# A change to a kernel

A Trainium2 kernel in raw Bass. Each change is traced through the code before it is run; then its result is given, and at the end why.

## The inputs

From the reference program:

~~~python
D_MODEL = 1024
BATCH = 1
SEQ = 512
DEPTH = 2
CTX_LEN = 256
GRID_W = 64
D_MIX = D_MODEL
D_CONV = D_MIX // 2
CONV_WIDTH = 31
H_MLSTM = 4
D_MLSTM = D_MIX - D_CONV
HD_MLSTM = D_MLSTM // H_MLSTM
MLSTM_CHUNK = 64
N_GATES = 4
EVEN_IN = 2 * D_CONV + 4 * D_MLSTM + N_GATES * H_MLSTM
D_POOL = D_MIX // 4
POOL_WINDOWS = (2, 4, 8, 16)
POOL_GROUP = D_POOL // len(POOL_WINDOWS)
HEAD_DIM = 128
N_Q_HEADS = (D_MIX - D_POOL) // HEAD_DIM
N_KV_HEADS = 2
Q_PER_KV = N_Q_HEADS // N_KV_HEADS
D_Q = N_Q_HEADS * HEAD_DIM
D_KV = N_KV_HEADS * HEAD_DIM
ODD_IN = D_POOL + D_Q + 2 * D_KV
Q_BLOCK = 128
ROPE_THETA = 10000.0
D_FF = 256 * ((8 * D_MODEL // 3 + 255) // 256)
FFN_CONV_WIDTH = 3
N_EVEN = (DEPTH + 1) // 2
N_ODD = DEPTH // 2
EPS = 1e-6
ADA_STD = 0.5
kernel_name = 'hybrid_conv_mlstm_pool_gqa_dit_block'
~~~

The reference program's inputs, by name, type and shape:

~~~text
x: float32 [1, 512, 1024]
c: float32 [1, 1024]
ctx: float32 [1, 256, 1024]
c_ctx: float32 [1024]
ada_w: float32 [2, 1024, 6144]
ada_b: float32 [2, 6144]
mix_pre_g: float32 [2, 1024]
mix_post_g: float32 [2, 1024]
ffn_pre_g: float32 [2, 1024]
ffn_post_g: float32 [2, 1024]
ffn_w_in: float32 [2, 1024, 5632]
ffn_conv_w: float32 [2, 3, 2816]
ffn_w_out: float32 [2, 2816, 1024]
even_w_in: float32 [1, 1024, 3088]
even_w_out: float32 [1, 1024, 1024]
conv_dw_w: float32 [1, 31, 512]
conv_ln_g: float32 [1, 512]
conv_ln_b: float32 [1, 512]
mlstm_gate_b: float32 [1, 4, 4]
mlstm_norm_g: float32 [1, 512]
odd_w_in: float32 [1, 1024, 1536]
odd_w_out: float32 [1, 1024, 1024]
pool_w: float32 [1, 4, 64, 64]
pool_scale: float32 [1, 256]
q_norm_g: float32 [1, 128]
k_norm_g: float32 [1, 128]
~~~

## The kernel

This version passes the check below. Parts that the changes do not touch are left out, as marked.

~~~python
from collections import namedtuple
from contextlib import ExitStack
import numpy as np
import concourse.bass as bass
from concourse import mybir
F32 = mybir.dt.float32
F32R = mybir.dt.float32r
ALU = mybir.AluOpType
ACT = mybir.ActivationFunctionType
AX = mybir.AxisListType
P = 128
D = 1024
KD = D // P
LAT = 512
CTX = 256
T = LAT + CTX
NT = T // P
NL = LAT // P
# ... lines 19 to 22 left out
HEADS = 4
HD = 128
GATE_COL = 3072
VW = HD + 1
N_VECTORS = 19
N_Q, N_KV = 6, 2
WINDOWS = (2, 4, 8, 16)
FFN_GROUPS = (8, 8, 6)
SEGS = {T: ((0, LAT), (LAT, T)), LAT: ((0, LAT),)}
HALF = TAPS // 2
# ... lines 33 to 43 left out
        self.eng, self.sem, self.count, self.reg, self.per, self.first = eng, sem, 0, None, 0, 0
    def done(self, ins):
        self.count += 1
        ins.then_inc(self.sem, 1)
        return self.value()
    def value(self):
        return self.count if self.reg is None else self.reg * self.per + self.count
    def wait(self, value=None):
        self.eng.wait_ge(self.sem, self.value() if value is None else value)
    def loop(self, reg, per):
        self.reg, self.per, self.first = reg, per, self.count
# ... lines 55 to 66 left out
        for g, size in enumerate(FFN_GROUPS):
# ... lines 68 to 76 left out
    for name, nt, ktiles in (("out0", NT, KD), ("down00", NT, 8), ("down01", NT, 8), ("down02", NT, 6),
                             ("out1", NL, KD), ("down10", NL, 8), ("down11", NL, 8), ("down12", NL, 6)):
# ... lines 79 to 87 left out
Chunk = namedtuple("Chunk", "vectors seq per_seq cols per_cols")
# ... lines 89 to 93 left out
EVEN = [Chunk((0, 1), q, 0, 4 + q, 0) for q in range(2)]
# ... lines 95 to 103 stand in the diff
        if s < NL:
# ... lines 105 to 113 left out
FIRST_TOUCH = [x[0] for x in TOUCHES]
# ... lines 115 to 121 stand in the diff
    U, G, N_GRANULES = plan()
    TOK = token_stages()
    ctx = ExitStack()
    with ctx:
        used = {}
        def sem(name):
            if name not in used:
                used[name] = ctx.enter_context(nc.semaphore(name))
            return used[name]
        base = (nc.sbuf_base + 31) // 32 * 32
        top = nc.sbuf_usable_end
        at = [base]
        def place(name, shape, dt=F32, offset=None):
            size = int(np.prod(shape[1:])) * (2 if dt == mybir.dt.bfloat16 else 4)
            if offset is None:
                offset = at[0]
                at[0] += (size + 31) // 32 * 32
                assert at[0] <= top, (name, at[0] - top)
            assert offset + size <= top, name
            return nc.alloc_sbuf_tensor_at(name, shape, dt, offset=offset)
        x = place("x", [P, NT, D])
        H0 = at[0]
        h_hi = place("h_hi", [P, KD, T], F32R)
        h_lo = place("h_lo", [P, KD, T], F32R)
        RAW = at[0]
        raw = place("raw", [P, 2, 4, 256])
        W_HI = at[0]
# ... lines 149 to 154 stand in the diff
        vec1 = place("vec1", [P, 84])
# ... lines 156 to 161 left out
        ysq = small[:, 36:48].rearrange("p (j q) -> p j q", q=2)
# ... lines 163 to 172 stand in the diff
        v_tok = place("v_tok", [P, NT, HEADS, VW], offset=A0 + 49152)
        EP0 = A0 + 49152 + 12384
# ... lines 175 to 180 left out
        ln_root = place("ln_root", [P, T], offset=ADA + 2048)
# ... lines 182 to 193 stand in the diff
        SCR = A0 + 73728
# ... lines 195 to 203 left out
        ada_0 = place("ada_0", [P, 6, KD, 2 * P], offset=A0)
# ... lines 205 to 215 stand in the diff
        rope = place("rope", [P, 2, LAT], offset=A0 + 28672)
# ... lines 217 to 230 left out
        acc = ctx.enter_context(nc.psum_tensor("acc", [P, 2, 2, 2 * 512], F32))
# ... lines 232 to 236 left out
        raw_full = [sem("raw_full0"), sem("raw_full1")]
        high, low = sem("w_high"), sem("w_low")
        unit_done = sem("unit_done")
        set_free = [sem("set0_free"), sem("set1_free")]
        ada_full = [sem(f"ada_full{q}") for q in range(4)]
        ada_used, ada_out = sem("ada_used"), sem("ada_out")
        adam_full = [sem("adam_full0"), sem("adam_full1")]
        adam_used = sem("adam_used")
        h_ready, h0_ready = sem("h_ready"), sem("h0_ready")
# ... lines 246 to 250 left out
        xt_full, xt_taken, cols_used, cols_taken = (sem(n) for n in ("xt_full", "xt_taken", "cols_used", "cols_taken"))
        gates_set, gates_out, gates_in = sem("gates_set"), sem("gates_out"), sem("gates_in")
        def psum_free(eng, u, i=0):
            eng.wait_ge(set_free[u % 2], u // 2 + 1 + i)
        def psum_full(eng, u, i=0):
            eng.wait_ge(unit_done, u + 1 + 2 * i)
        def psum_read(eng, u, i=0):
            eng.wait_ge(set_free[u % 2], u // 2 + 2 + i)
# ... lines 259 to 261 left out
        w_even_out = a["even_w_out"][0].rearrange("(k p) n -> p k n", p=P)
        w_odd = a["odd_w_in"][0].rearrange("(k p) n -> p k n", p=P)
        w_odd_out = a["odd_w_out"][0].rearrange("(k p) n -> p k n", p=P)
# ... lines 265 to 270 stand in the diff
            s_ = (U["turned"] + j // 3) % 2
# ... lines 272 to 299 left out
        def granule_used(eng, name, m):
            t = TOK[name]
            a, g = divmod(m, t.half)
            if g < t.half - 1:
                eng.wait_ge(part_used, t.granules + a * (t.half - 1) + g + 1)
            else:
                tiles_full(eng, name, a, t.nt - 1)
# ... lines 307 to 310 left out
        def load(sp, n, src, i=0):
            sp.wait_ge(low, n + 3 + 4 * i)
            kt = src.shape[1]
            sp.dma_start(raw[:, n % 2, 0:kt, :], src).then_inc(raw_full[n % 2], 16)
        def load_unit(sp, n, w, col, i=0):
            for part in range(2):
                load(sp, n + part, w[:, 4 * part:4 * part + 4, bass.ds(col, 256)], i)
        def load_token(sp, name, w, first, k):
            n, half = G[name] + k, TOK[name].half
# ... lines 320 to 326 stand in the diff
                sp.dma_start(ada_w[:, part], w_ada[l][:, 2 * part:2 * part + 2, bass.ds(cols * 512, 512)]
                             ).then_inc(ada_full[part], 16)
        @block.sync
        def _(sp):
# ... lines 331 to 397 left out
            def gates_everywhere(row, dst, streams):
                for s in range(streams):
                    sp.dma_start(dst[:, s, :], g_dram[row + s].partition_broadcast(P)).then_inc(gates_in, 16)
            def load_beside(name, w, first, order):
                seq, l, cols = BESIDE[name]
                for what, k in order:
                    if what == "k":
# ... lines 405 to 418 stand in the diff
                    for j in range(2):
                        load_unit(sp, G["in1"] + 2 * j, w, 256 * j)
                    sp.wait_ge(unit_done, U["in1"])
# ... lines 422 to 497 left out
        def ada_columns(pe, u, i, c, of):
# ... lines 499 to 504 left out
            return last
        def beside_columns(pe, name, e):
            pe.wait_ge(ada_used, 4 * (BESIDE[name][0] + e) + 8)
# ... lines 508 to 514 stand in the diff
            s = u % 2
            psum_free(pe, u, i)
            for part in range(2):
                slot = (n + part) % 4
                pe.wait_ge(low, n + part + 5 + 4 * i)
# ... lines 520 to 533 left out
        def first_products(pe, u, n, rhs, segs, ready, between):
            for e, (t0, t1) in enumerate(segs):
                for x in range(2):
# ... lines 537 to 539 left out
                    for part in range(2):
                        m_ = n + 2 * x + part
                        if not e:
                            pe.wait_ge(low, m_ + 5)
                        if not x and not part:
                            ready(e)
                        for kk in range(4):
# ... lines 547 to 554 stand in the diff
                    between(2 * e + x)
        def turn(pe, name, j):
            q = TOK[name].chain + j
            pe.wait_ge(xn_ready, NT + q + 1)
            if j >= 2:
                pe.wait_ge(t_ready, KD + q - 1)
                pe.wait_ge(t_other, q - 1)
# ... lines 562 to 580 stand in the diff
                        if j >= 2:
                            pe.wait_ge(tile_free, t.tiles + (j - 2 if j < 4 else nt + j - 2) + 1)
                        if j == 1 and name in BESIDE:
                            pe.wait_ge(cols_taken, list(BESIDE).index(name) + 1)
                        for g in range(half):
# ... lines 586 to 590 left out
                            if g == half - 1:
                                last.then_inc(unit_done if j == nt - 1 else tile_full, 1)
# ... lines 593 to 596 left out
# ... lines 597 to 607 stand in the diff
                            pe.wait_ge(cols_taken, list(BESIDE).index(name) + 1)
                        last = step(a, g, j)
                        if g == half - 1:
# ... lines 611 to 618 stand in the diff
                pass
            def transpose(dst, src, rows_=P):
                return nc.tensor.transpose(dst, src, ident[0:rows_, 0:rows_])
# ... lines 622 to 698 left out
            def weigh(hd, q):
                for e, (d, t0, t1) in STEPS[q]:
                    pe.wait_ge(sem("p_ready"), 16 * hd + e + 1)
                    for t in range(t0 // P, t1 // P):
                        b, c = divmod(6 * d + t, 3)
                        dst = acc[:, 0, b // 2, (b % 2) * 512 + c * VW:(b % 2) * 512 + (c + 1) * VW]
                        last = nc.tensor.matmul(dst, probs[e % 4][:, t * P - t0:t * P - t0 + P], v_tok[:, ORDER[q], hd, :],
                                                start=(q, d, t) == FIRST_TOUCH[b], stop=(q, d, t) == LAST_TOUCH[b],
                                                skip_group_check=True)
                    last.then_inc(sem("p_used"), 1)
# ... lines 709 to 719 left out
            for z, (kind, hd, q) in enumerate(ITEMS):
# ... lines 721 to 728 left out
                        pe.wait_ge(sem("merged_ready"), of + 1)
# ... lines 730 to 737 left out
                else:
# ... lines 739 to 748 stand in the diff
                        pe.wait_ge(sem("sums_taken_rev"), hd)
                    weigh(*pending)
                pending = (hd, q) if kind == "S" else None
                if not z:
                    spread_sums(lambda t, t0, t1, c: ln_sq[t][:, t0:t1], 1, lambda t: pe.wait_ge(sem("ln_sq_ready"), t + 1)
                                ).then_inc(sem("ln_var"), 1)
                    psum_free(pe, U["mlstm"] + 1)
# ... lines 756 to 761 stand in the diff
                segs, nt = SEGS[tokens], tokens // P
                for g, off, count, chunks in SEGMENTS[l]:
# ... lines 764 to 775 left out
                    if off + count == FFN_GROUPS[g] // 2:
# ... lines 777 to 783 stand in the diff
# ... lines 784 to 888 left out
        def _(act):
            sa = Steps(act, sem("act_step"))
            mods_flat = mods[:, :, :, :, :].rearrange("p l c k s -> p l (c k) s")
            def take_high(n, i=0):
# ... lines 893 to 899 stand in the diff
# ... lines 900 to 948 left out
            def edge(name, l, comp):
# ... lines 950 to 966 stand in the diff
# ... lines 967 to 975 left out
# ... lines 976 to 984 stand in the diff
# ... lines 985 to 1105 left out
            def conv_silu(first):
                for t in (first, first + 1):
                    act.wait_ge(sem("conv_normed"), t + 1)
                    for (t0, t1), c in conv_segs:
                        last = nc.scalar.activation(conv_u[:, t, c:c + t1 - t0], conv_u[:, t, c:c + t1 - t0], ACT.Silu,
                                                    bias=vec0[:, 84 + t:85 + t], scale=vec0[:, 80 + t:81 + t])
                    sa.done(last)
            def conv_high(t):
                sa.wait()
                for (t0, t1), c in conv_segs:
                    last = nc.scalar.activation(h_hi[:, t, t0:t1], conv_u[:, t, c:c + t1 - t0], ACT.Copy)
                last.then_inc(sem("conv_high"), 1)
            def finish(hd):
                act.wait_ge(sem("h_summed"), hd + 1)
                for j in range(NT):
                    if hd and not j:
                        act.wait_ge(sem("hss_ready"), hd)
                    last = nc.scalar.activation(sq_junk[:, j, :], h_tok[:, j, :], ACT.Square, accum_out=hss[:, 0, j:j + 1])
                last.then_inc(sem("hss_ready"), 1)
                act.wait_ge(sem("hss_recip"), hd + 1)
# ... lines 1126 to 1132 stand in the diff
                for e, (d, t0, t1) in STEPS[q][first:end]:
# ... lines 1134 to 1139 left out
            for kind, hd, q in ITEMS:
                if kind == "S":
# ... lines 1142 to 1144 left out
                    if (hd, q) == (0, 1):
# ... lines 1146 to 1167 stand in the diff
                act.wait_ge(sem("pads_zero"), l + 1)
# ... lines 1169 to 1174 stand in the diff
                            take_ada(1, u, chunks[0], i)
# ... lines 1176 to 1182 stand in the diff
# ... lines 1183 to 1261 left out
        def _(dve):
            sd = Steps(dve, sem("dve_step"))
# ... lines 1264 to 1274 stand in the diff
                        w, scale = ada_w[:, k // 2, k % 2, :], cond[:, k, x_:x_ + 1]
                        if not k:
                            ins = nc.vector.tensor_scalar(of[e], w, scale, None, ALU.mult)
                        else:
                            if k % 2 == 0:
                                dve.wait_ge(ada_used, used(k - 1))
                            else:
                                sd.wait(sd.value() - (nv - 1))
                            ins = nc.vector.scalar_tensor_tensor(of[e], w, scale, of[e], ALU.mult, ALU.add)
                        if k % 2 and e == nv - 1:
                            ins.then_inc(ada_used, 1)
                        else:
                            sd.done(ins)
# ... lines 1288 to 1294 stand in the diff
            def gain_scale(l, comp, col, streams=2):
                for s in range(streams):
                    last = nc.vector.scalar_tensor_tensor(mods[:, l, comp, :, s], mods[:, l, comp, :, s], 1.0,
                                                          (vec1 if l else vec0)[:, col:col + KD], ALU.add, ALU.mult)
                return last
            def gain_gate(l, comp, col, streams=2):
                for s in range(streams):
                    last = vt(mods[:, l, comp, :, s], mods[:, l, comp, :, s], (vec1 if l else vec0)[:, col:col + KD], ALU.mult)
                return last
# ... lines 1304 to 1322 left out
            def summed(name, g, a, j):
# ... lines 1324 to 1333 left out
                else:
                    ins = nc.vector.tensor_copy(dst, src)
                if a and j == t.nt - 1:
# ... lines 1337 to 1363 stand in the diff
                    for m in range(t.half - 1):
# ... lines 1365 to 1370 left out
            def edge(name, l, comp, rows_in):
# ... lines 1372 to 1374 left out
                def normed(j):
                    q = t.chain + j
                    dve.wait_ge(x_new, q + 1)
# ... lines 1378 to 1388 stand in the diff
                    for j in range(nt):
# ... lines 1390 to 1396 stand in the diff
                            normed(j - 1)
# ... lines 1398 to 1420 left out
                if not mixer:
# ... lines 1422 to 1429 stand in the diff
            nc.vector.memset(ones[:, :], 1.0).then_inc(sem("ones_set"), 1)
# ... lines 1431 to 1548 left out
            def conv_normed(t):
# ... lines 1550 to 1554 left out
                last.then_inc(sem("conv_normed"), 1)
            def conv_low(t):
                dve.wait_ge(sem("conv_high"), t + 1)
                for (t0, t1), c in conv_segs:
                    last = vt(h_lo[:, t, t0:t1], conv_u[:, t, c:c + t1 - t0], h_hi[:, t, t0:t1].bitcast(F32), ALU.subtract)
# ... lines 1560 to 1566 stand in the diff
            def weighted(z, hd, q, first, end):
                nonlocal masked
                for e, (d, t0, t1) in STEPS[q][first:end]:
# ... lines 1570 to 1577 left out
                    nc.vector.scalar_tensor_tensor(p_, acc[:, 1, z % 2, t0:t1], scale, p_, ALU.mult, ALU.mult
# ... lines 1579 to 1584 stand in the diff
                                                           gcols[:, 2 + d, :, hd + 4 * d].rearrange("p (b c) -> p b c", b=2),
                                                           ALU.mult, ALU.max))
                sd.wait()
                vt(den[:, 1, 2:4, :], sums[1], den[:, 0, 2:4, :], ALU.max).then_inc(sem("den_read"), 1)
# ... lines 1589 to 1594 left out
                    dve.wait_ge(sem("merged_ready"), hd)
                nc.vector.tensor_tensor(h_tok[:, :, :].rearrange("p (b c) t -> p b c t", b=2), head_sums_of(0),
                                        w_[:, 0:NT].rearrange("p (b c) -> p b c", b=2).unsqueeze(3).to_broadcast([P, 2, 3, HD]),
                                        ALU.mult).then_inc(sem("sums_taken_fwd"), 1)
            def reverse_sums(hd):
                dve.wait_ge(sem("sums_taken_rev"), hd + 1)
                dve.wait_ge(sem("sums_taken_fwd"), hd + 1)
                for t in range(NT):
# ... lines 1603 to 1628 stand in the diff
                    conv_inverse(256 * (q - 2))
                if (hd, q) == (0, 1):
                    unit_low(28)
# ... lines 1632 to 1660 stand in the diff
                    last = nc.vector.memset(gpad[:, :, c:c + 1], 0.0)
                last.then_inc(sem("pads_zero"), 1)
                for g, off, count, chunks in SEGMENTS[l]:
                    tile, pair = sum(FFN_GROUPS[:g]) + 2 * off, FT // 2 * l + sum(FFN_GROUPS[:g]) // 2 + off
                    with turns(dve, count) as i:
                        sd.loop(i, 5 + 4 * len(chunks or ()))
                        u, n = U[f"up{l}{g}"] + 2 * off, G[f"up{l}{g}"] + 4 * off
                        if chunks:
# ... lines 1669 to 1674 stand in the diff
# ... lines 1675 to 1677 left out
                                for (t0, t1), c0 in segs:
# ... lines 1679 to 1682 left out
                                    else:
                                        ins = nc.vector.tensor_scalar(dst, src, c, None, ALU.mult)
                                if w == 2 and m:
# ... lines 1686 to 1692 stand in the diff
                        if chunks:
                            dve.wait_ge(ada_out, TAKEN[chunks] + 2 + 2 * i)
                        k = bass.ds(2 * i + 2 * off, 2)
                        hid_ = hid[:, k, 0:tokens]
                        vt(hid_, hid_, acc[:, u % 2, :, 0:tokens], ALU.mult).then_inc(set_free[u % 2], 1)
# ... lines 1698 to 1791 left out
            def head_low(hd):
                dve.wait_ge(sem("o_high"), hd + 1)
                c = (hd % 2) * 512
                vt(h_lo[:, 2 + hd, 0:LAT], acc[:, 1, 1, c:c + 512], h_hi[:, 2 + hd, 0:LAT].bitcast(F32), ALU.subtract
                   ).then_inc(h_ready, 1)
# ... lines 1797 to 1878 left out
# ... lines 1879 to 1885 stand in the diff
# ... lines 1886 to 1891 left out
~~~

## The check

Each version is built for the chip and then run in the instruction-level simulator with its race detector on. The run must end, and the outputs must be finite and agree with the reference within bounds. A version can fail by a data race, a semaphore race, a deadlock, NaN or inf, wrong values, a read of memory that it has not written, or a refusal by the build. The simulator fills memory that was never written with NaN and refuses most reads of bytes that still belong to an earlier tile.

## Change 1, to the kernel above

~~~diff
--- before.py
+++ after.py
@@ -95,9 +95,12 @@
 TAKEN = {FIRST: 2, SECOND: 8, THIRD: 10, FOURTH: 16}
 BESIDE = {"out0": (2, 0, 8), "down00": (10, 0, 10)}
 SEGMENTS = (((0, 0, 1, None), (0, 1, 3, FIRST), (1, 0, 1, SECOND), (1, 1, 3, THIRD), (2, 0, 1, FOURTH), (2, 1, 2, None)),
-            tuple((g, 0, size // 2, None) for g, size in enumerate(FFN_GROUPS)))
+            ((0, 0, 1, None), (0, 1, FFN_GROUPS[0] // 2 - 1, None))
+            + tuple((g, 0, size // 2, None) for g, size in enumerate(FFN_GROUPS) if g))
 TokenStage = namedtuple("TokenStage", "nt half edge tiles granules sums squares chain")
 ORDER = (4, 5, 0, 1, 2, 3)
+def pair_of(name, g):
+    return PAIRS[name][g] if name in PAIRS else g
 def mlstm_steps():
     steps, e = [], 0
     for s in ORDER:
@@ -115,7 +118,7 @@
 LAST_TOUCH = [x[-1] for x in TOUCHES]
 ITEMS = [("S", 0, q) for q in range(6)]
 ITEMS += [("X", h - 1, 0) if q == "X" else ("S", h, q) for h in range(1, HEADS) for q in (0, 1, 2, "X", 3, 4, 5)]
-ITEMS += [("X", HEADS - 1, 0)]
+PAIRS = {"out0": (2, 0, 1, 3)}
 ADA_PARTS = {(0, 4): (0, 1), (0, 5): (2, 3)}
 ADA_PARTS |= {(h, 2): (0, 1, 2, 3) for h in (1, 2, 3)}
 def build(nc, a, out):
@@ -149,6 +152,8 @@
         w_hi = place("w_hi", [P, 4, 4, 256], F32R)
         W_LO = at[0]
         w_lo = place("w_lo", [P, 4, 4, 256], F32R)
+        W_EDGE = at[0]
+        w_edge = place("w_edge", [P, 2, 4, 256], F32R)
         ident = place("ident", [P, P])
         ones = place("ones", [P, P])
         vec0 = place("vec0", [P, 92])
@@ -163,10 +168,9 @@
         xsq, eps, gate_b, mark = small[:, 48:54], small[:, 54:55], small[:, 55:57], small[:, 57:69]
         ADA = at[0]
         ada_w = place("ada_w", [P, 4, 2, 512])
-        ada_acc = place("ada_acc", [P, 512])
         A0 = at[0]
         ARENA = top // 32 * 32 - A0
-        assert ARENA >= 83960, ARENA
+        assert ARENA >= 84000, ARENA
         qkov = place("qkov", [P, 16, T], offset=A0)
         negM = place("negM", [P, 2, 2, T], offset=A0 + 8 * T * 4)
         sig_b = place("sig_b", [P, 4, T], offset=A0 + 8 * T * 4)
@@ -182,12 +186,13 @@
         probs_3 = place("probs_3", [P, LAT], offset=U0 + 4 * U_LEN * 4)
         probs = [probs_012[:, 0, :], probs_012[:, 1, :], probs_012[:, 2, :], probs_3[:, :]]
         h_rev = place("h_rev", [P, NT, P], offset=A0 + 4 * T * 4)
-        h_tok = place("h_tok", [P, NT, P], offset=ADA + 5120)
-        merged = place("merged", [P, T], offset=ADA + 8192)
-        sq_junk = place("sq_junk", [P, NT, P], offset=ADA + 11264)
-        gcols = place("gcols", [P, 4, NT, 8], offset=ADA)
-        den = place("den", [P, 2, 4, 3], offset=ADA + 1024)
-        hss = place("hss", [P, 2, NT], offset=ADA + 1280)
+        h_tok = place("h_tok", [P, NT, P], offset=W_EDGE + 1024)
+        merged = [place(f"merged{hd}", [P, T], offset=H0 + (KD + 4 + hd) * T * 4) for hd in range(HEADS)]
+        sq_junk = place("sq_junk", [P, NT, P], offset=W_EDGE + 4096)
+        gcols = place("gcols", [P, 4, NT, 8], offset=W_EDGE)
+        den = place("den", [P, 2, 4, 3], offset=W_EDGE + 768)
+        hss = place("hss", [P, 2, NT], offset=W_EDGE + 896)
+        ada_s = place("ada_s", [P, 2, 2, 512], offset=A0 + 24576)
         hid_hi = place("hid_hi", [P, 8, T], F32R, offset=A0)
         hid_lo = place("hid_lo", [P, 8, T], F32R, offset=A0 + 24576)
         y = place("y", [P, NT, D], offset=A0 + 49152)
@@ -205,11 +210,13 @@
         xT = place("xT", [P, KD, T], offset=A0 + 49152)
         vrows = place("vrows", [P, 6, P], offset=W_LO + 3 * 4096)
         ada_m = place("ada_m", [P, 2, 4, 256], offset=RAW)
-        ada_c = place("ada_c", [P, 3, 512], offset=A0 + 36864)
-        ada_d = place("ada_d", [P, 512], offset=SCR + 8192)
+        ada_c = place("ada_c", [P, 4, 512], offset=A0 + 36864)
+        ada_acc = place("ada_acc", [P, 512], offset=SCR + 6176)
+        ada_d = place("ada_d", [P, 512], offset=SCR + 8224)
         ada_r = place("ada_r", [P, 512], offset=SCR + 8192)
-        sums_even = [[ada_acc[:, :], ada_c[:, 0, :]], [ada_c[:, 1, :], ada_c[:, 2, :]]]
+        sums_even = [[ada_c[:, 2 * q + e, :] for e in range(2)] for q in range(2)]
         sums_of = [ada_acc[:, :], ada_d[:, :]]
+        sums_beside = {"out0": [[ada_s[:, e, x_, :] for x_ in range(2)] for e in range(2)], "down00": [sums_of, sums_of]}
         inb = place("inb", [P, 8, LAT], offset=A0)
         kT = place("kT", [P, N_KV, T], offset=A0 + 16384)
         v1 = place("v1", [P, NT, N_KV * HD], offset=A0 + 22528)
@@ -265,6 +272,9 @@
         w_ffn_in = [a["ffn_w_in"][l].rearrange("(k p) n -> p k n", p=P) for l in range(2)]
         w_ffn_out = [a["ffn_w_out"][l].rearrange("(k p) n -> p k n", p=P) for l in range(2)]
         w_ada = [a["ada_w"][l].rearrange("(k p) n -> p k n", p=P) for l in range(2)]
+        early = {G["up00"], G["in1"] + 1, G["up10"]}
+        def w_of(n):
+            return (w_edge[:, 0], w_edge[:, 1]) if n in early else (w_hi[:, n % 4], w_lo[:, n % 4])
         def bank(s_, m, h):
             return acc[:, s_, m, 512 * h:512 * h + 512]
         def v_bank(j):
@@ -320,7 +330,8 @@
             a, g = divmod(k, half)
             sp.wait_ge(low, n + 3)
             sp.dma_start(raw[:, n % 2].rearrange("p (k a) c -> p k (a c)", k=2),
-                         w[:, first + 2 * g:first + 2 * g + 2, 512 * a:512 * a + 512]).then_inc(raw_full[n % 2], 16)
+                         w[:, first + 2 * pair_of(name, g):first + 2 * pair_of(name, g) + 2, 512 * a:512 * a + 512]
+                         ).then_inc(raw_full[n % 2], 16)
         def load_ada(sp, seq, l, cols, i=0, per=0):
             for part in range(4):
                 sp.wait_ge(ada_used, 4 * seq + part + 1 + 4 * per * i)
@@ -405,14 +416,16 @@
                         load_token(sp, name, w, first, k)
                     else:
                         load_ada(sp, seq + k, l, cols + k)
+            sp.wait_ge(sem("conv_normed"), 4)
+            load_beside("out0", w_even_out, 0, (("c", 0),))
             sp.wait_ge(adam_used, 8)
             load_beside("out0", w_even_out, 0, (("k", 4), ("k", 5)))
             sp.wait_ge(gates_set, 1)
             gate_rows(0, 0, 2, 2)
-            load_beside("out0", w_even_out, 0, (("c", 0), ("c", 1), ("k", 6)))
+            load_beside("out0", w_even_out, 0, (("c", 1),))
             sp.wait_ge(gates_out, 32)
             gates_everywhere(0, gates[0], 2)
-            load_beside("out0", w_even_out, 0, (("k", 7),))
+            load_beside("out0", w_even_out, 0, (("k", 6), ("k", 7)))
             for l in range(2):
                 if l:
                     w = w_odd
@@ -508,7 +521,8 @@
             for q in range(4):
                 for x_ in range(2):
                     at_ = 8 * e + 2 * q + x_
-                    last = nc.tensor.matmul(bank(1 - U[name] % 2, 1, 0)[:, at_:at_ + 1], sums_of[x_][:, q * P:(q + 1) * P],
+                    last = nc.tensor.matmul(bank(1 - U[name] % 2, 1, 0)[:, at_:at_ + 1],
+                                            sums_beside[name][e][x_][:, q * P:(q + 1) * P],
                                             ones[:, 0:1], start=True, stop=True)
             last.then_inc(cols_used, 1)
         def product(pe, u, n, rhs, ready, segs=SEGS[T], i=0, ada=None, of=None, halves=(0, 1), amid=None):
@@ -547,8 +561,8 @@
                             k = 4 * part + kk
                             for m in range(2):
                                 c = slice(m * P, (m + 1) * P)
-                                for q, (w, x_) in enumerate(((w_hi, rhs[0]), (w_hi, rhs[1]), (w_lo, rhs[0]))):
-                                    last = nc.tensor.matmul(acc[:, s, m, t0:t1], w[:, m_ % 4, kk, c], x_[:, k, t0:t1],
+                                for q, (w, x_) in enumerate(((0, rhs[0]), (0, rhs[1]), (1, rhs[0]))):
+                                    last = nc.tensor.matmul(acc[:, s, m, t0:t1], w_of(m_)[w][:, kk, c], x_[:, k, t0:t1],
                                                             start=(k == 0 and q == 0), stop=(k == KD - 1 and q == 2))
                     if e == len(segs) - 1:
                         last.then_inc(unit_done, 1)
@@ -562,19 +576,20 @@
             for k in range(KD):
                 last = nc.tensor.transpose(turned_bank(name, j, k), xn[j % 2][:, k * P:(k + 1) * P], ident[:, :])
             last.then_inc(turned, 1)
-        def token_products(pe, name, lhs, ready):
+        def token_products(pe, name, lhs, ready, freed=None, amid=None):
             t, d, n = TOK[name], U[name], G[name]
             nt, half = t.nt, t.half
             def step(a, g, j):
                 m_ = n + a * half + g
                 for kk in range(2):
-                    k = 2 * g + kk
+                    k = 2 * pair_of(name, g) + kk
                     for q, (w, x_) in enumerate(((w_hi, lhs[0]), (w_lo, lhs[0]), (w_hi, lhs[1]))):
                         last = nc.tensor.matmul(tile_bank(name, a, j), x_[:, k, j * P:(j + 1) * P],
                                                 w[:, m_ % 4, 2 * kk:2 * kk + 2, :].rearrange("p a c -> p (a c)"),
-                                                start=(k == 0 and q == 0), stop=(k == 2 * half - 1 and q == 2))
+                                                start=(g == 0 and kk == 0 and q == 0), stop=(g == half - 1 and kk == 1 and q == 2))
                 return last
-            psum_free(pe, d)
+            if not freed:
+                psum_free(pe, d)
             for a in range(2):
                 if a and t.edge:
                     for j in range(nt):
@@ -597,11 +612,14 @@
                     continue
                 for g in range(half):
                     pe.wait_ge(low, n + a * half + g + 5)
-                    ready(2 * g)
-                    ready(2 * g + 1)
+                    ready(2 * pair_of(name, g))
+                    ready(2 * pair_of(name, g) + 1)
                     for j in range(nt):
                         if not g and not a and j == 4 or not g and a and not j:
-                            psum_read(pe, d - 1)
+                            if freed:
+                                freed()
+                            else:
+                                psum_read(pe, d - 1)
                         if not g and a and j >= 2:
                             pe.wait_ge(tile_free, t.tiles + j - 1)
                         if not g and a and j == 1 and name in BESIDE:
@@ -611,8 +629,10 @@
                             last.then_inc(unit_done if a and j == nt - 1 else tile_full, 1)
                     if g < half - 1:
                         last.then_inc(part_used, 1)
-                    if not a and g % 2 and name in BESIDE:
-                        beside_columns(pe, name, g // 2)
+                    if amid and g == 1:
+                        amid()
+                    if not a and name in BESIDE and (g % 2 if not freed else g >= 2):
+                        beside_columns(pe, name, g - 2 if freed else g // 2)
         @block.tensor
         def _(pe):
             def always(k):
@@ -739,10 +759,7 @@
                     pe.wait_ge(sem("hn_ready"), hd + 1)
                     for j in range(NT):
                         last = transpose(acc[:, 1, z % 2, j * P:(j + 1) * P], h_tok[:, j, :])
-                if z < len(ITEMS) - 1:
-                    last.then_inc(sem("slot_full"), 1)
-                else:
-                    last.then_inc(unit_done, 2)
+                last.then_inc(sem("slot_full"), 1)
                 if pending:
                     if pending[1] == 0 and hd:
                         pe.wait_ge(sem("sums_taken_fwd"), hd)
@@ -756,6 +773,15 @@
                 if kind == "S":
                     for part in ADA_PARTS.get((hd, q), ()):
                         ada_part(hd, part)
+            weigh(*pending)
+            def sums_out():
+                pe.wait_ge(sem("sums_taken_fwd"), HEADS)
+                pe.wait_ge(sem("sums_taken_rev"), HEADS)
+            def last_turned():
+                pe.wait_ge(sem("hn_ready"), HEADS)
+                for j in range(NT):
+                    last = transpose(bank(0, j // 3, 0)[:, (j % 3) * P:(j % 3 + 1) * P], h_tok[:, j, :])
+                last.then_inc(unit_done, 2)
             def tile_wait(name, e):
                 pe.wait_ge(h_tile, TOK[name].chain + 2 * e + 2)
             def ffn(l, edge, tokens):
@@ -777,7 +803,8 @@
                         hid0 = sum(FFN_GROUPS[:g]) // 2 + FT // 2 * l
                         token_products(pe, f"down{l}{g}", (hid_hi, hid_lo),
                                        lambda k: pe.wait_ge(sem("hid_ready"), hid0 + k // 2 + 1))
-            token_products(pe, "out0", h, lambda k: pe.wait_ge(sem("conv_low") if k < 4 else h_ready, k % 4 + 1))
+            token_products(pe, "out0", h, lambda k: pe.wait_ge(sem("conv_low") if k < 4 else h_ready, k % 4 + 1),
+                           freed=sums_out, amid=last_turned)
             ffn(0, "out0", T)
             first_products(pe, U["in1"], G["in1"], h, [(0, 256), (256, 512)], lambda e: tile_wait("down02", e),
                            lambda e: turn(pe, "down02", NT - 2 + e) if e < 2 else None)
@@ -893,7 +920,8 @@
                 if n >= N_GRANULES:
                     return
                 act.wait_ge(raw_full[n % 2], loaded(n, i))
-                nc.scalar.activation(w_hi[:, n % 4], raw[:, n % 2], ACT.Copy).then_inc(high, 1)
+                dst = w_of(n)[0]
+                nc.scalar.activation(dst, raw[:, n % 2], ACT.Copy).then_inc(high, 1)
             def unit_high(n, i=0):
                 take_high(n, i)
                 take_high(n + 1, i)
@@ -950,17 +978,19 @@
                 t, n = TOK[name], G[name]
                 nt, half, on = t.nt, t.half, name != "down12"
                 behind = 1 if name[:3] == "out" else 2
-                for g in range(half - 1):
+                for g in range(name == "out0", half - 1):
                     granule_used(act, name, g)
                     take_high(n + g + 4)
                 for j in range(nt):
                     y_squares(name, 0, j)
                 granule_used(act, name, half - 1)
                 take_high(n + half + 3)
+                if on:
+                    take_high(n + half + 4)
                 act.wait_ge(y_eps, EDGES.index(name) + 1)
                 for j in range(nt):
                     if j == nt - 1 and on:
-                        for g in range(2):
+                        for g in range(1, half - 1):
                             granule_used(act, name, half + g)
                             take_high(n + half + g + 4)
                     y_squares(name, 1, j)
@@ -976,9 +1006,8 @@
                     if j >= behind:
                         tile_high(name, j - behind)
                 if on:
-                    for g in range(2, half):
-                        granule_used(act, name, half + g)
-                        take_high(n + half + g + 4)
+                    granule_used(act, name, 2 * half - 1)
+                    take_high(n + 2 * half + 3)
                     for j in range(nt - behind, nt):
                         tile_half(name, j, l, comp)
                         tile_high(name, j)
@@ -1126,7 +1155,7 @@
                 nc.scalar.activation(hss[:, 1, :], hss[:, 1, :], ACT.Sqrt).then_inc(sem("hss_root"), 1)
             def head_out(hd):
                 act.wait_ge(sem("merged_ready"), hd + 1)
-                nc.scalar.activation(h_hi[:, 4 + hd, :], merged[:, :], ACT.Copy).then_inc(sem("mix_high"), 1)
+                nc.scalar.activation(h_hi[:, 4 + hd, :], merged[hd][:, :], ACT.Copy).then_inc(sem("mix_high"), 1)
             def exps(hd, q, first, end):
                 if q == 0 and not first:
                     act.wait_ge(sem(f"m_in{hd % 2}"), 16 * (hd // 2 + 1))
@@ -1146,22 +1175,25 @@
                         unit_high(G["o"] + 4)
                     if q == 1 and hd:
                         finish(hd - 1)
-                        if hd >= 2:
-                            conv_silu(2 * hd - 4)
                     if q == 3 and hd:
                         head_out(hd - 1)
-                    if hd >= 2 and q in (2, 3):
-                        conv_high(2 * hd - 6 + q)
                     if q == 5:
                         if hd < HEADS - 1:
                             exps(hd + 1, 0, 0, 2)
+                        else:
+                            conv_silu(0)
                         act.wait_ge(sem("den_read"), hd + 1)
                         nc.scalar.activation(h_rev[:, :, :].rearrange("p (b c) t -> p b c t", b=2), head_sums_of(1), ACT.Copy
                                              ).then_inc(sem("sums_taken_rev"), 1)
-                        if hd == HEADS - 1:
-                            finish(hd)
-                elif hd == HEADS - 1:
-                    head_out(hd)
+            conv_high(0)
+            conv_high(1)
+            finish(HEADS - 1)
+            conv_silu(2)
+            conv_high(2)
+            conv_high(3)
+            granule_used(act, "out0", 0)
+            take_high(G["out0"] + 4)
+            head_out(HEADS - 1)
             def ffn(l, tokens):
                 segs = SEGS[tokens]
                 first_pair = FT // 2 * l
@@ -1169,6 +1201,8 @@
                 for g, off, count, chunks in SEGMENTS[l]:
                     with turns(act, count) as i:
                         u, n, pair = U[f"up{l}{g}"] + 2 * off, G[f"up{l}{g}"] + 4 * off, first_pair + sum(FFN_GROUPS[:g]) // 2 + off
+                        if n in early:
+                            take_high(n + 4)
                         psum_full(act, u, i)
                         act.wait_ge(sem("ffn_conv"), pair + 1 + i)
                         if chunks:
@@ -1176,7 +1210,9 @@
                         for (t0, t1), c in zip(segs, (G_LAT, G_CTX)):
                             last = nc.scalar.activation(gpad[:, :, c:c + t1 - t0], acc[:, u % 2, :, t0:t1], ACT.Copy)
                         last.then_inc(set_free[u % 2], 1)
-                        unit_high(n + 4, i)
+                        if n not in early:
+                            take_high(n + 4, i)
+                        take_high(n + 5, i)
                         u, n = u + 1, n + 2
                         act.wait_ge(sem("ffn_conv"), pair + 2 + i)
                         k = bass.ds(2 * i + 2 * off, 2)
@@ -1264,11 +1300,11 @@
             mods_flat = mods[:, :, :, :, :].rearrange("p l c k s -> p l (c k) s")
             def vt(out_, in0, in1, op):
                 return nc.vector.tensor_tensor(out_, in0, in1, op)
-            def ada_sums(c, of, i=0):
+            def ada_sums(c, of, i=0, first=0, end=KD):
                 seq, nv = c.seq, len(c.vectors)
                 def used(k):
                     return 4 * seq + 5 + k // 2 + 4 * c.per_seq * i
-                for k in range(KD):
+                for k in range(first, end):
                     if k % 2 == 0:
                         dve.wait_ge(ada_full[k // 2], 16 * (seq + 1) + 16 * c.per_seq * i)
                     for e, x_ in enumerate(c.vectors):
@@ -1288,7 +1324,8 @@
             def take_low(n, i=0):
                 if n < N_GRANULES:
                     dve.wait_ge(high, n + 1 + 4 * i)
-                    vt(w_lo[:, n % 4], raw[:, n % 2], w_hi[:, n % 4].bitcast(F32), ALU.subtract).then_inc(low, 1)
+                    hi, lo = w_of(n)
+                    vt(lo, raw[:, n % 2], hi.bitcast(F32), ALU.subtract).then_inc(low, 1)
             def unit_low(n, i=0):
                 take_low(n, i)
                 take_low(n + 1, i)
@@ -1337,27 +1374,28 @@
                     ins.then_inc(set_free[U[name] % 2], 1)
                 else:
                     ins.then_inc(tile_free, 1)
+            def beside_taken(name):
+                seq, l, cols = BESIDE[name]
+                of = list(BESIDE).index(name)
+                dve.wait_ge(cols_used, 2 * of + 2)
+                k = slice(4 * cols, 4 * cols + 8)
+                vt(mods_flat[:, l, k, :], bank(1 - U[name] % 2, 1, 0)[:, 0:16].rearrange("p (t s) -> p t s", s=2),
+                   (vec1 if l else vec0)[:, k].unsqueeze(2).to_broadcast([P, 8, 2]), ALU.add).then_inc(cols_taken, 1)
+                dve.wait_ge(cols_taken, of + 1)
+                if name == "out0":
+                    gain_scale(0, 4, 64)
+                else:
+                    gain_gate(0, 5, 72).then_inc(gates_set, 1)
             def first_half(name, g):
                 t, n = TOK[name], G[name]
-                if name in BESIDE:
-                    seq, l, cols = BESIDE[name]
-                    of = list(BESIDE).index(name)
                 for m in range(t.half - 1):
                     if name in BESIDE and m % 2 == 0:
                         if m:
-                            dve.wait_ge(cols_used, 2 * of + 1)
-                        ada_sums(Chunk((0, 1), seq + m // 2, 0, 0, 0), sums_of)
+                            dve.wait_ge(cols_used, 2 * list(BESIDE).index(name) + 1)
+                        ada_sums(Chunk((0, 1), BESIDE[name][0] + m // 2, 0, 0, 0), sums_of)
                     take_low(n + m + 4)
                 if name in BESIDE:
-                    dve.wait_ge(cols_used, 2 * of + 2)
-                    k = slice(4 * cols, 4 * cols + 8)
-                    vt(mods_flat[:, l, k, :], bank(1 - U[name] % 2, 1, 0)[:, 0:16].rearrange("p (t s) -> p t s", s=2),
-                       (vec1 if l else vec0)[:, k].unsqueeze(2).to_broadcast([P, 8, 2]), ALU.add).then_inc(cols_taken, 1)
-                    dve.wait_ge(cols_taken, of + 1)
-                    if name == "out0":
-                        gain_scale(0, 4, 64)
-                    else:
-                        gain_gate(0, 5, 72).then_inc(gates_set, 1)
+                    beside_taken(name)
             def token_part(name, g, a):
                 t, n = TOK[name], G[name]
                 if a:
@@ -1378,11 +1416,14 @@
                     if j >= 2:
                         dve.wait_ge(turned, q - 1)
                     x_normed(j, NT + q)
-                first_half(name, 2)
+                if name != "out0":
+                    first_half(name, 2)
                 dve.wait_ge(gates_in, rows_in)
                 for j in range(nt):
                     summed(name, 2, 0, j)
                 take_low(n + half + 3)
+                if on:
+                    take_low(n + half + 4)
                 dve.wait_ge(y_square, t.squares + nt)
                 nc.vector.tensor_scalar(ysq[:, 0:nt, 0], ysq[:, 0:nt, 0], EPS, None, ALU.add).then_inc(y_eps, 1)
                 if not mixer:
@@ -1390,7 +1431,8 @@
                         vt(y[:, j, 0:512], y[:, j, 0:512], gates[idx][:, stream(j), 0:512], ALU.mult)
                 for j in range(nt):
                     if j == nt - 1 and on:
-                        unit_low(n + half + 4)
+                        for m in range(1, half - 1):
+                            take_low(n + half + m + 4)
                     summed(name, 2, 1, j)
                     if on and not mixer:
                         if j:
@@ -1422,8 +1464,7 @@
                     nc.vector.memset(poolw[:, :, :], 0.0).then_inc(sem("poolw_zero"), 1)
                     normed(nt - 1)
                     tile_low(name, nt - 3)
-                for m in range(2, half):
-                    take_low(n + half + m + 4)
+                take_low(n + 2 * half + 3)
                 for j in range(nt - (1 if mixer else 2), nt):
                     tile_half(name, j, l, comp)
                     tile_low(name, j)
@@ -1560,7 +1601,7 @@
                 last.then_inc(sem("conv_low"), 1)
             def head_low(hd):
                 dve.wait_ge(sem("mix_high"), hd + 1)
-                vt(h_lo[:, 4 + hd, :], merged[:, :], h_hi[:, 4 + hd, :].bitcast(F32), ALU.subtract).then_inc(h_ready, 1)
+                vt(h_lo[:, 4 + hd, :], merged[hd][:, :], h_hi[:, 4 + hd, :].bitcast(F32), ALU.subtract).then_inc(h_ready, 1)
             scale = float(HD) ** -0.5
             masked = 0
             w_ = den[:, 1].rearrange("p b c -> p (b c)")
@@ -1579,6 +1620,11 @@
                                                    ).then_inc(sem("p_ready"), 1)
             def forward_sums(hd):
                 dve.wait_ge(sem("p_used"), 16 * (hd + 1))
+                if hd == HEADS - 1:
+                    dve.wait_ge(adam_used, 8)
+                    dve.wait_ge(ada_out, 2)
+                    sd.done(vt(mods_flat[:, 0, 24:32, :], acc[:, 0, 1, 944:960].rearrange("p (t s) -> p t s", s=2),
+                               vec0[:, 24:32].unsqueeze(2).to_broadcast([P, 8, 2]), ALU.add))
                 sums = [acc[:, 0, d, :].rearrange("p (b x) -> p b x", b=2)[:, :, HD:3 * VW:VW] for d in range(2)]
                 for d in (1, 0):
                     sd.done(nc.vector.scalar_tensor_tensor(den[:, 0, 2 * d:2 * d + 2, :], sums[d], -1.0,
@@ -1603,26 +1649,22 @@
                     last = nc.vector.scalar_tensor_tensor(h_tok[:, t, :], h_rev[:, t, :], w_[:, 6 + t:7 + t], h_tok[:, t, :],
                                                           ALU.mult, ALU.add)
                 last.then_inc(sem("h_summed"), 1)
-            def head_normed(hd):
+            def head_inverse(hd):
                 dve.wait_ge(sem("hss_ready"), hd + 1)
                 sd.done(nc.vector.tensor_scalar(hss[:, 1, :], hss[:, 0, :], 1.0 / HD, EPS, ALU.mult, ALU.add))
                 sd.wait()
                 nc.vector.reciprocal(hss[:, 1, :], hss[:, 1, :]).then_inc(sem("hss_recip"), 1)
+            def head_normed(hd):
                 dve.wait_ge(sem("hss_root"), hd + 1)
                 vt(h_tok[:, :, :], h_tok[:, :, :], hss[:, 1, :].unsqueeze(2).to_broadcast([P, NT, P]), ALU.mult
                    ).then_inc(sem("hn_ready"), 1)
+            beside = [Chunk((0, 1), BESIDE["out0"][0] + e, 0, 0, 0) for e in range(2)]
+            sums_e = sums_beside["out0"]
             for z, (kind, hd, q) in enumerate(ITEMS):
-                if z < len(ITEMS) - 1:
-                    dve.wait_ge(sem("slot_full"), z + 1)
-                else:
-                    psum_full(dve, U["mlstm"] + 1)
+                dve.wait_ge(sem("slot_full"), z + 1)
                 if kind == "X":
-                    if hd:
-                        dve.wait_ge(h_ready, hd)
-                    nc.vector.scalar_tensor_tensor(merged[:, :], acc[:, 1, z % 2, 0:T], vec0[:, 88 + hd:89 + hd],
+                    nc.vector.scalar_tensor_tensor(merged[hd][:, :], acc[:, 1, z % 2, 0:T], vec0[:, 88 + hd:89 + hd],
                                                    qkov[:, 12 + hd, :], ALU.mult, ALU.mult).then_inc(sem("merged_ready"), 1)
-                    if hd == HEADS - 1:
-                        head_low(hd)
                     continue
                 weighted(z, hd, q, 2 if hd and not q else 0, 4)
                 if hd == 0 and q in (2, 3, 4):
@@ -1632,29 +1674,46 @@
                 if q == 0 and hd:
                     reverse_sums(hd - 1)
                 if q == 1 and hd:
+                    head_inverse(hd - 1)
                     head_normed(hd - 1)
                 if hd == 1 and q in (2, 3, 4, 5):
                     conv_normed(q - 2)
                 if hd and q == 4:
                     head_low(hd - 1)
-                if hd >= 2 and q in (3, 4):
-                    conv_low(2 * hd - 7 + q)
+                if hd == HEADS - 1 and q in (3, 4):
+                    ada_sums(beside[0], sums_e[0], first=q - 3, end=q - 2)
                 if q == 5:
                     if hd < HEADS - 1:
                         dve.wait_ge(sem("slot_full"), z + 2)
                         weighted(z + 1, hd + 1, 0, 0, 2)
                     forward_sums(hd)
-                    if hd == HEADS - 1:
-                        reverse_sums(hd)
-                        head_normed(hd)
-            dve.wait_ge(sem("merged_ready"), HEADS)
-            dve.wait_ge(adam_used, 8)
-            dve.wait_ge(ada_out, 2)
-            vt(mods_flat[:, 0, 24:32, :], acc[:, 0, 1, 944:960].rearrange("p (t s) -> p t s", s=2),
-               vec0[:, 24:32].unsqueeze(2).to_broadcast([P, 8, 2]), ALU.add)
+            last = HEADS - 1
             gain_gate(0, 2, 56).then_inc(gates_set, 1)
+            reverse_sums(last)
+            conv_low(0)
+            conv_low(1)
+            head_inverse(last)
+            ada_sums(beside[0], sums_e[0], first=2, end=4)
+            head_normed(last)
+            ada_sums(beside[0], sums_e[0], first=4, end=6)
+            conv_low(2)
+            conv_low(3)
+            take_low(G["out0"] + 4)
+            ada_sums(beside[0], sums_e[0], first=6)
+            psum_full(dve, U["mlstm"] + 1)
+            for m in range(2):
+                c = slice(m * T // 2, (m + 1) * T // 2)
+                ins = nc.vector.scalar_tensor_tensor(merged[last][:, c], bank(0, m, 0)[:, 0:T // 2], vec0[:, 88 + last:89 + last],
+                                                     qkov[:, 12 + last, c], ALU.mult, ALU.mult)
+            ins.then_inc(sem("merged_ready"), 1)
+            ada_sums(beside[1], sums_e[1], end=2)
+            head_low(last)
+            take_low(G["out0"] + 5)
             nc.vector.tensor_copy(mark[:, 3:4], ident[:, 0:1]).then_inc(set_free[0], 1)
             nc.vector.tensor_copy(mark[:, 4:5], ident[:, 0:1]).then_inc(set_free[1], 1)
+            ada_sums(beside[1], sums_e[1], first=2)
+            take_low(G["out0"] + 6)
+            beside_taken("out0")
             def ffn(l, tokens):
                 segs = tuple(zip(SEGS[tokens], (G_LAT, G_CTX)))
                 for c in (0, LAT + 1, T + 2):
@@ -1669,6 +1728,8 @@
                             dve.wait_ge(unit_done, u + 2 * i)
                             for e in range(2):
                                 ada_sums(chunks[e], sums_of[e:], i)
+                        if n in early:
+                            take_low(n + 4)
                         psum_read(dve, u, i)
                         for w in range(3):
                             for m in range(2):
@@ -1686,7 +1747,9 @@
                                     ins.then_inc(sem("ffn_conv"), 1)
                                 else:
                                     sd.done(ins)
-                        unit_low(n + 4, i)
+                        if n not in early:
+                            take_low(n + 4, i)
+                        take_low(n + 5, i)
                         u, n = u + 1, n + 2
                         psum_full(dve, u, i)
                         dve.wait_ge(sem("ffn_silu"), pair + 1 + i)
@@ -1879,7 +1942,7 @@
 def kernel(**inputs):
     import concourse.bacc as bacc
     from concourse.bass_utils import run_bass_kernel_spmd
-    nc = bacc.Bacc("TRN2", target_bir_lowering=False, num_devices=1, dynamic_dma_scratch_size=8192)
+    nc = bacc.Bacc("TRN2", target_bir_lowering=False, num_devices=1, dynamic_dma_scratch_size=1024)
     arrays, a = {}, {}
     for name, x in [(n, inputs[n]) for n in _INS] + list(constants().items()):
         x = np.ascontiguousarray(x)
~~~

### Trace

1. Hunks in order, no judgement.
- SEGMENTS: layer 1 group 0 is split into count 1 and count 3. `pair_of` is added.
- ITEMS loses `("X", 3, 0)`. `PAIRS` gives out0 the k-pair order (2, 0, 1, 3).
- SBUF: `w_edge` is new (8192 B) and `ada_acc` leaves the linear part. `gcols`, `den`, `hss`, `h_tok` and `sq_junk` move into W_EDGE. `merged` becomes four tiles over h_lo rows 4..7. `ada_s` goes to A0+24576. `ada_c` gets four rows, and `ada_acc`/`ada_d` go to SCR+6176/+8224.
- `sums_beside` and `early`/`w_of` are new.
- SP: `load_token` uses the pair order. The beside loads are reordered after `conv_normed` 4.
- PE: `beside_columns` sources, `first_products` weights, `token_products(freed, amid)`, `sums_out` and `last_turned`.
- ACT: `take_high` destinations, edge look-ahead, tail of mLSTM, ffn takes.
- DVE: split `ada_sums`, `take_low`, `beside_taken`, mLSTM tail, edge and ffn takes.
- DMA scratch goes from 8192 to 1024.

2. Space. Linear use rises by 8192 − 2048 = 6144 B, and the scratch falls by 7168 B. If `top` follows the scratch, ARENA gains 1024 B while the assert rises by 40. `ada_d` ends at 73728 + 8224 + 2048 = 84000, exactly the asserted figure. How `sbuf_usable_end` uses the scratch is not printed; nothing here points to a refusal.

3. W_EDGE overlay. `gcols` 0..768, `den` 768..864, `hss` 896..944, `h_tok` 1024..4096, `sq_junk` 4096..7168, within 8192. The first `w_edge` write is ACT's `take_high(n + half + 4)` in edge out0, after `granule_used(act, name, half - 1)`. For m = 3 that is `tiles_full(eng, name, a, t.nt - 1)`, so PE is past `last_turned`, which waited `hn_ready` 4. The readers of `h_tok`, `hss` and `den` all precede it.

4. `merged[hd]` at H0 + (8+4+hd)·3072 is h_lo row 4+hd. `head_low` subtracts in place at identical addresses, after `mix_high`, which ACT posts after `merged_ready`. Each head has its own row, so dropping the `h_ready` wait loses nothing.

5. Early granules. For out0, half = 4: n+8 = up00 goes to `w_edge`; n+9 and n+10 follow granules 5 and 6; n+11 follows granule 7. In ffn, n+4 takes the ring slot that up00 skipped, free since out0's granule 4. For down02, half = 3: n+6 follows granule 2, n+7 = in1+1 goes to `w_edge`, n+8 follows granule 4, n+9 follows granule 5. The slots agree, provided G is consecutive.

6. Split `ada_sums`. At (3,3) k = 0 runs, at (3,4) k = 1. Does `sd.wait(sd.value() - (nv - 1))` still cover k = 0? Any intervening `sd.done` only raises the value waited for, so the wait is stricter. Even k above 0 waits on `ada_used`. Seq 2 starts from 12 (baseline 4 plus 8) and ends at 16.

7. `ada_s`. Rows for e = 0 cover A0+24576..28672 and for e = 1 run to 32768, inside `negM`. Head 3's copy would start at 30720 if the first axis is `hd % 2`; that row is first written after `psum_full`, when head 3's exps are over. The negM indexing is left out, so it stays open, with no finding.

8. Which PSUM set is which at out0? Weigh sums are in `acc[:, 0, ...]`, score slots in `acc[:, 1, z % 2]`. PE takes `psum_free(pe, U["mlstm"] + 1)` after the first score item and before the first weigh, so unit mlstm+1 owns set 0 and mlstm set 1. `last.then_inc(unit_done, 2)` closes both, and out0 follows as unit mlstm+2, set 1. This agrees with the new code: tiles 0..3 start with no `psum_free`, covered by weigh's `p_ready` 64, and j == 4 waits `sums_taken_fwd` and `sums_taken_rev` 4, which guard set 0. So `1 - U["out0"] % 2` is 0.

9. Who uses bank(0,1,0) now? `last_turned` writes `bank(0, j // 3, 0)[:, (j % 3) * P:...]`: j = 3..5 fill bank(0,1,0) columns 0..383. DVE then reads `bank(0, m, 0)[:, 0:T // 2]`, for m = 1 the same 384 columns. `beside_columns` writes `bank(1 - U[name] % 2, 1, 0)[:, at_:at_ + 1]`, also bank(0,1,0): columns 0..7 for e = 0 and 8..15 for e = 1. The three overlap in bytes.

10. PE order in half a = 0: g = 0 (pair 2), g = 1 (pair 0), then `amid()` = `last_turned`, posting `unit_done` 2. Next g = 2 (pair 1), then `beside_columns(pe, name, g - 2)` with e = 0. Does any wait between put it after DVE's read of the transposed head?
- `low` for granule 2: its take is not among the new tail takes, which are granules 4, 5 and 6 only.
- `ready` for k = 2, 3: `conv_low` 3 and 4. `conv_low(3)` is issued before `take_low(G["out0"] + 4)`, ahead of the read.
- `beside_columns` waits `ada_used` 4·(2+0)+8 = 16. The sixteenth increment comes from `ada_sums(beside[0], sums_e[0], first=6)`, which DVE issues immediately before `psum_full(dve, U["mlstm"] + 1)` and the two merged instructions.
- The `j == 4` and a = 1 waits do not fire at g = 2.
The definition is printed in full between its first wait and `cols_used`, so no hidden wait stands there.

11. Thus DVE's m = 1 read of bank(0,1,0) columns 0..383 and PE's start=True writes to columns 0..7 have no ordering edge. DVE waits for PE's `unit_done`, but PE does not wait for `merged_ready`, `h_ready` or a set release before writing. The Trainium skill's PSUM page says that TensorE writing and VectorE reading one bank and quadrant at once raises PSUM_COLLISION and returns wrong data, and asks for semaphores by bank. The products of g = 2 sit between, but they supply time and no order.

12. Is e = 1 similar? At g = 3 PE first needs `ready(6)` and `ready(7)`, that is `h_ready` 4, posted by `head_low(3)` after the merged read, and `ada_used` 20. That one is ordered. Half a = 1, tile 0 is likewise behind `h_ready` 4. Only e = 0 is exposed.

13. The old order for comparison: the last head went through a slot in set 1 and out0 waited on `psum_free(d)` and `psum_read(d - 1)`, released by the two `mark` copies after the merged read. Those waits were removed for out0 and replaced by `sums_out`, which speaks only of the weigh sums.

14. Semaphore progress. SP's `conv_normed` 4 comes at head 1. `gates_set` 1 is posted after `forward_sums(3)`, which waits `adam_used` 8 and `ada_out` 2, produced by earlier PE and ACT work. `last_turned` needs `hn_ready` 4, which does not depend on it. No cycle shows.

15. Weighing. Space, overlays, rings and counts close as far as printed; the negM layout and `tile_bank` are unseen. The unordered pair in bank(0,1,0) exists on every schedule and depends only on out0 using set 1, which three printed places support. The forecast is a data race between PE's first beside columns and DVE's read of the last head.

Verdict before the run: it fails with a data race (chance of passing: 20 in 100).

### Result

The version failed with a data race.

~~~text
PsumBankConflict: PSUM bank conflict (core 0): PE WRITE(acc) and the earlier DVE READ(acc) both use PSUM bank 2, partitions 0-31, and nothing orders them: the earlier instruction is DVE instruction #440 and engine PE is only synchronized with DVE instructions through #438.
Prior Instruction I-10638 : DVE TensorScalarPtr out=[dt.float32@merged3_84_set+384:[[768, 128], [1, 384]]] in=[dt.float32@acc_set+1024:[[4096, 128], [1, 384]], dt.float32@vec0_58_set+91:[[92, 128], [1, 1]], dt.float32@qkov_66_set+11904:[[12288, 128], [1, 384]]] op0=AluOpType.mult reverse0=False op1=AluOpType.mult reverse1=False apply_transpose=False is_tensor_scalar_addr=False is_scalar_tensor_tensor=True is_tensor_tensor_scan=False negate_second_output=False  update:S[merged_ready]++1
Current Instruction I-2971 :  PE Matmult wait:S[ada_used]>=16 out=[dt.float32@acc_set+1024:[[4096, 128], [1, 1]]] in=[dt.float32@ones_57_set:[[128, 128], [1, 1]], dt.float32@ada_s_89_set:[[2048, 128], [1, 128]]] start_tensor_calc=True stop_tensor_calc=True tile_size=(128, 128) tile_position=(0, 0) 
~~~

## Trying a fix

Steps 9 to 11 of the trace found this: DVE #440 reads `acc_set+1024`, bank 2, as `last_turned` left it, and PE's column write I-2971 waits only on `ada_used` >= 16. PE has seen DVE through #438, just before the two merged reads. The first column call must wait for `merged_ready` 4.

~~~diff
--- before.py
+++ after.py
@@ -633,4 +633,6 @@
                         amid()
                     if not a and name in BESIDE and (g % 2 if not freed else g >= 2):
+                        if freed:
+                            pe.wait_ge(sem("merged_ready"), HEADS)
                         beside_columns(pe, name, g - 2 if freed else g // 2)
         @block.tensor
~~~

`merged_ready` rises once per head, and its fourth increment sits on #440, behind the m = 0 read in DVE's queue, so both reads precede the columns. No cycle arises: DVE's merged reads need `unit_done` from `last_turned`, which PE issues after granule 1, ahead of the new wait. For e = 1 the wait is already met. The risk is a hidden second fault in the unseen `tile_bank`, the `negM` layout or the granule ring; none shows in printed lines. Chance of passing: 80 in 100.

The patched version passed the check.

The run confirms that one PE wait orders the first columns behind DVE's read of the last head; the patched version was not run on a chip. The patch cures the fault and keeps the new layout and order. It gives up the first columns' freedom to start before the merged reads; granule 3 already had to wait for `h_ready` 4. The wait for `merged_ready` is not the only mend. DVE could instead issue `ada_sums(beside[0], sums_e[0], first=6)` after the two merged reads, so that `ada_used` 16 would itself cover them; that order was not run.

## Why change 1 failed

The rule is the PSUM page's: guard each bank and quadrant with a semaphore. The count that the writer waits for has to be raised by the reader's own instruction, by a later compute instruction or a drain on its engine, or by other work, on whichever engine, that is itself ordered after the read.

Before the change, out0's `psum_free` and `psum_read` stood ahead of every column write, and the `mark` copies that release them come after the last merged read.

A chip lacks the order too: a late DVE read could find column 0 overwritten, or collide with PE's write. Whether the g = 2 products would always give DVE enough time is not run.

The trace in hindsight. The forecast was right, and steps 9 to 11 decided it. Step 8's set number for out0, inferred because the plan lines are left out, is confirmed by the matmul's output address in the message: `1 - U[name] % 2` is 0. DVE's offset follows from the literal 0 in `bank(0, m, 0)`.

Step 12's claim that e = 1 is ordered holds: `h_ready` 4 comes from `head_low(last)`, after the merged read.

Step 7 (negM layout), step 2 (`sbuf_usable_end`) and step 5 ("provided G is consecutive") rested on what is not printed. The patched version passes with its space and early granules untouched by the repair, so these satisfy the check. The trace named no second fault, and the patched version's run showed none.

To carry over. When a result moves into a PSUM bank that another helper also writes, check that the writer's wait is on the reader's own increment or on one that is ordered after the read, on whichever engine; a count posted by work the reader's engine issues earlier does not cover the read.
